# A change to a kernel

A Trainium2 kernel in Tile. Each change is traced through the code before it is run; then its result is given, and at the end why.

## The inputs

From the reference program:

~~~python
D_MODEL = 1024
BATCH = 1
SEQ = 256
DEPTH = 2
MEM_LEN = 256
D_RG = 1024
RG_BLOCKS = 4
RG_BLOCK = D_RG // RG_BLOCKS
RG_C = 8.0
CONV_W = 4
D_ML = 1024
ML_HEADS = 4
ML_HEAD_DIM = D_ML // ML_HEADS
ML_CHUNK = 128
D_XA = 1024
XA_HEADS = 4
XA_HEAD_DIM = D_XA // XA_HEADS
N_BRANCH = 3
N_IN = 2 * D_RG + 2 * D_ML + 2 * ML_HEADS + D_XA + N_BRANCH * D_MODEL
D_FF = 3584
N_EXPERTS = 8
TOP_K = 2
MOE_BLOCK = 128
N_DENSE = (DEPTH + 1) // 2
N_MOE = DEPTH // 2
EPS = 1e-6
DEPTH_2 = 1
GRID_W = 64
DILATED_GROUPS = ((128, 1), (512, 4), (2048, 16))
N_GROUPS_A = len(DILATED_GROUPS)
HEADS_PER_GROUP_A = 8
HEAD_DIM_A = 64
N_HEADS_A = N_GROUPS_A * HEADS_PER_GROUP_A
GROUP_WIDTH_A = HEADS_PER_GROUP_A * HEAD_DIM_A
A_QKV_WIDTH = 3 * N_HEADS_A * HEAD_DIM_A
BAND_BLK = 64
N_HEADS_B = 8
N_KV_B = 2
GQA_GROUP_B = N_HEADS_B // N_KV_B
HEAD_DIM_B = 128
B_Q_WIDTH = N_HEADS_B * HEAD_DIM_B
B_KV_WIDTH = N_KV_B * HEAD_DIM_B
ROPE_THETA = 10000.0
Q_BLOCK = 128
N_BRANCHES = 2
def setup_inputs(seed=0):
    out = dict(first_inputs(seed))
    for name, value in second_inputs(seed + 1).items():
        if name != "x":
            out[name + "_2"] = value
    return out
def setup_inputs(seed=0):
    import zlib
    import numpy as np
    out = dict(_drawn_inputs(seed))
    spreads = {}
    factors = {'rg_b_a': 8.0,
     'rg_b_x': 4.617,
     'ml_b_i': 64.0,
     'mem_norm_g': 7.066,
     'mix_norm_2': 6.999,
     'b_gate_2': 8.0,
     'q_norm_2': 8.0,
     'k_norm_2': 8.0,
     'ffn2_norm_2': 2.901}
    for name, (base, spread) in spreads.items():
        noise = np.random.default_rng([zlib.crc32(name.encode()), seed]).standard_normal(out[name].shape)
        drawn = base * np.exp(spread * noise) if base else spread * noise
        out[name] = jnp.asarray(drawn.astype(out[name].dtype))
    for name, factor in factors.items():
        out[name] = (out[name] * factor).astype(out[name].dtype)
    return out
~~~

## The kernel

This version passes the check below. Parts that the changes do not touch are left out, as marked.

~~~python
import math
from contextlib import ExitStack
import numpy as np
import concourse.bass as bass
import concourse.tile as tile
from concourse import mybir
F32 = mybir.dt.float32
F32R = mybir.dt.float32r
I32 = mybir.dt.int32
U32 = mybir.dt.uint32
AF = mybir.ActivationFunctionType
OP = mybir.AluOpType
# ... lines 13 to 17 left out
DK = D // P
# ... lines 19 to 66 left out
    at, n = {}, 0
# ... lines 68 to 72 left out
        at[name] = n
# ... lines 74 to 77 left out
    at, n = {}, 0
    for name, w in CST:
        at[name] = (n, w)
# ... lines 81 to 83 left out
    at, n = _cst_index()
# ... lines 85 to 104 left out
def layout(x):
# ... lines 106 to 110 left out
    a["mem"] = fm(f["mem"][0])
    a["cst"], a["rope"] = _constants()
    at, n = _prm_index()
# ... lines 114 to 196 left out
class Kernel:
# ... lines 198 to 200 left out
        self.stream = ctx.enter_context(tc.tile_pool(name="stream", bufs=1))
# ... lines 202 to 210 left out
    def t2k(self, dt=F32):
        return self.act.tile([P, 512], dt, name=self.name("a"), tag="a", bufs=A_BUFS)
    def t4k(self, dt):
        return self.act.tile([P, 2, 512], dt, name=self.name("d"), tag="d", bufs=D_BUFS)
    def pair(self):
        return HL(self.t4k(F32R))
    def half(self, key):
        t = self.open.pop(key, None)
        if t is None:
            t = self.open[key] = self.t4k(F32)
            return t[:, 0, :]
        return t[:, 1, :]
# ... lines 223 to 226 left out
    def run(self, steps, small=False, before=lambda i, j: None):
# ... lines 228 to 245 left out
        def do_split():
# ... lines 247 to 249 left out
            for s in parts(ns):
                if small:
                    t = self.t2k()
# ... lines 253 to 281 left out
    def mm3(self, out, lh, ll, rh, rl, first, last):
        mm = self.nc.tensor.matmul
        mm(out, lh, rh, start=first, stop=False)
        mm(out, lh, rl, start=False, stop=False)
        mm(out, ll, rh, start=False, stop=last)
    def tt(self, out, a, b, op=OP.mult):
        self.nc.vector.tensor_tensor(out=out, in0=a, in1=b, op=op)
    def stt(self, out, a, s, b, op0, op1):
        return self.nc.vector.scalar_tensor_tensor(out, a, s, b, op0=op0, op1=op1)
    def ts(self, out, a, s1, s2=None, op0=OP.mult, op1=None):
# ... lines 292 to 297 left out
    def split(self, src, hi, lo, scale=None):
# ... lines 299 to 301 left out
        else:
            self.actf(hi, src, AF.Identity, scale=scale)
            self.stt(lo, src, scale, hi.bitcast(F32), OP.mult, OP.subtract)
    def split_pair(self, src, hi, lo, scales):
# ... lines 306 to 308 left out
        for s, c in zip(halves, scales):
            self.stt(lo[:, s], src[:, s], c, hi.bitcast(F32)[:, s], OP.mult, OP.subtract)
    def two(self):
        return self.t2k(F32R), self.t2k(F32R)
    def split2k(self, src, scale=None, pair=False):
        x = self.pair() if pair else self.two()
        self.split(src, *x, scale)
        return x
    def rsqrt(self, src, n, scale):
# ... lines 318 to 320 left out
        self.ts(v, src, scale, EPS, OP.mult, OP.add)
        self.ts(ti, v.bitcast(I32), 1, None, OP.logical_shift_right)
        self.ts(vh, v, -0.5)
        self.ts(ti, ti, -1.0, float(0x5F3759DF), OP.mult, OP.add)
        cur = ti.bitcast(F32)
        for _ in range(3):
            self.tt(a, cur, cur)
            self.tt(a, a, vh)
            self.stt(y, a, 1.5, cur, OP.add, OP.mult)
# ... lines 330 to 356 left out
    def zmm(self, w, x, nk=DK):
        hi, lo = w
        p = self.psum()
        for k in range(nk):
            for m in range(2):
                o = k * 256 + m * P
                self.mm3(p[:, m * T:(m + 1) * T], hi[:, o:o + P], lo[:, o:o + P],
                         self.fx(x, k, 0), self.fx(x, k, 1), k == 0 and m == 0, k == nk - 1 and m == 1)
        return p
# ... lines 366 to 379 left out
    def zfold(self, w, x, out, nk=DK):
        ps = [self.psum() for _ in range(2)]
        self.wide(w, x, [(p, m) for m, p in enumerate(ps)], nk)
        for m, p in enumerate(ps):
            o = out[:, m * T:(m + 1) * T]
            self.nc.scalar.copy(o, p[:, T:])
            self.tt(o, p[:, :T], o, OP.add)
        return out
# ... lines 388 to 403 left out
    def prm(self, name, l=None, i=0, n=1, half=False):
        at = self.prm_at[name if l is None else (name, l)]
        return (self.prmh_t if half else self.prm_t)[:, at + i:at + i + n]
# ... lines 407 to 409 left out
    def setup(self):
# ... lines 411 to 415 left out
        self.memt = [self.half("mem") for _ in range(4)]
# ... lines 417 to 431 left out
    def late_setup(self):
# ... lines 433 to 449 left out
        z = self.t2k()
        nc.vector.memset(z, 0.0)
        nc.scalar.copy(z[:, 0:P], self.ident)
        nc.scalar.copy(z[:, T + P:], self.ident)
        nc.scalar.copy(self.pad, z.rearrange("p (a t) -> p a t", a=2))
        self.softplus()
    def log1p_exp_neg(self, e, out, tmp):
        s, s2 = tmp
        self.ts(s, e, 2.0, None, OP.add)
        self.nc.vector.reciprocal(s, s)
        self.tt(s, s, e)
        self.tt(s2, s, s)
        self.ts(out, s2, 1.0 / 17, 1.0 / 15, OP.mult, OP.add)
        for c in (13, 11, 9, 7, 5, 3, 1):
            self.tt(out, out, s2)
            self.ts(out, out, 1.0 / c, None, OP.add)
        self.stt(out, out, 2.0, s, OP.mult, OP.mult)
    def softplus(self):
        lam = self.cst.tile([P, 16], F32, name="lam")
        self.nc.sync.dma_start(lam, self.A["lam"])
        e, a, b, o = (self.cst.tile([P, 16], F32, name=f"sp{i}") for i in range(4))
        self.actf(e, lam, AF.Abs)
        self.actf(e, e, AF.Exp, scale=-1.0)
        self.log1p_exp_neg(e, o, (a, b))
        self.ts(a, lam, -1.0, 0.0, OP.mult, OP.max)
        self.tt(o, o, a, OP.add)
        self.m2sp = self.cst.tile([P, 16], F32, name="m2sp")
        self.m4sp = self.cst.tile([P, 16], F32, name="m4sp")
        self.ts(self.m2sp, o, -2.0)
        self.ts(self.m4sp, o, -4.0)
    def norm_scaled(self, g, rs):
        hs = []
        for j in range(4):
            t = self.t2k()
            self.tt(t.rearrange("p (k t) -> p k t", k=2), self.X_pair(j), rs[:, None, :].to_broadcast([P, 2, T]))
            hs.append(self.pair())
            self.split_pair(t, *hs[j], [g[:, 2 * j + m:2 * j + m + 1] for m in range(2)])
        return hs
    def X_pair(self, j):
        return self.Xt[j]
    def xm(self, m):
        return self.Xt[m // 2][:, m % 2, :]
    def new_acc(self):
        self.acc = self.t1k()
        return self.acc
    def normalized(self, es, sums):
        r = self.small(len(es))
        self.nc.vector.reciprocal(r, sums)
        for i, e in enumerate(es):
            self.ts(e, e, r[:, i:i + 1])
    def mixer(self, l):
        nc, A = self.nc, self.A
        S = {}
        steps = []
        def step(chunks, fn):
            return Step(chunks, fn)
        wz = lambda i, c: A[f"wz{l}"][4 * i + c]
        def mem_prep():
            g = self.prm("mem_norm_g", l, 0, 8)
            S["mem"] = [self.pair() for _ in range(4)]
            for j in range(4):
                self.split_pair(self.memt[j], *S["mem"][j], [g[:, 2 * j + m:2 * j + m + 1] for m in range(2)])
        def mem_sq():
            self.macc = self.t1k()
            for m in range(DK):
                self.sumsq(m, self.f2(self.memt, m), self.macc)
        def mem_norm():
            self.mcol = self.cst.tile([P, 2], F32, name="mcol")
            self.ts(self.mcol, self.rstd_cols(self.macc), 1.0)
        def mem_rows():
            self.mrow = self.cst.tile([P, T], F32, name="mrow")
            nc.scalar.copy(self.mrow, self.rows(self.mcol))
        def x_sq():
            for m in range(DK):
                self.norm_post(m)
        def x_cols():
            self.xcol = self.rstd_cols(self.acc)
        def x_rows():
            self.xrow = self.t1k()
            nc.scalar.copy(self.xrow, self.rows(self.xcol))
        def x_norm():
# ... lines 531 to 544 stand in the diff
                p = self.zmm_tok(w, S["mem"])
                S["mv", c] = self.two()
                self.split_pair(p, *S["mv", c], [self.mcol[:, t:t + 1] for t in range(2)])
# ... lines 548 to 554 stand in the diff
                g = self.zfold(w, S["h"], self.half("g"))
                for m in range(2):
                    s = slice(m * T, (m + 1) * T)
                    self.actf(g[:, s], g[:, s], AF.Tanh, scale=0.5,
                              bias=self.prm("b_merge", l, b * 8 + 2 * c + m, half=True))
                S["g", b, c] = g
            return step([wz(5 + b, c)], fn)
        def ogate(c):
            def fn(w):
                S["o", c] = self.zfold(w, S["h"], self.half("o"))
                self.actf(S["o", c], S["o", c], AF.Tanh, scale=0.5)
            return step([wz(3, c)], fn)
        def xs(h):
            def fn():
                qh, ql = S.pop(("mq", h))
                kh, kl = S.pop(("mk", h))
                p = self.psum()
                for t in range(2):
                    for d in range(2):
                        o = d * T + t * P
                        self.mm3(p[:, t * T:(t + 1) * T], qh[:, o:o + P], ql[:, o:o + P],
                                 kh[:, d * T:(d + 1) * T], kl[:, d * T:(d + 1) * T], d == 0, d == 1)
                mx, sm = self.small(2), self.small(2)
                nc.vector.tensor_reduce(mx, p.rearrange("p (t m) -> p t m", t=2), axis=AX.X, op=OP.max)
                self.ts(mx, mx, -1.0)
                e = self.t2k()
                for t in range(2):
                    s = slice(t * T, (t + 1) * T)
                    self.actf(e[:, s], p[:, s], AF.Exp, bias=mx[:, t:t + 1], accum_out=sm[:, t:t + 1])
                self.normalized([e[:, t * T:(t + 1) * T] for t in range(2)], sm)
                S["xe", h] = e
            return step([], fn)
        def xt(h):
            def fn():
                S["xp", h] = self.split2k(self.transposed(S.pop(("xe", h))))
            return step([], fn)
        def xv(h):
            def fn():
                ph, pl = S.pop(("xp", h))
                vh, vl = S.pop(("mv", h))
                p = self.psum()
                for d in range(2):
                    for t in range(2):
                        o = t * T + d * P
                        self.mm3(p[:, d * T:(d + 1) * T], vh[:, o:o + P], vl[:, o:o + P],
                                 ph[:, t * T:(t + 1) * T], pl[:, t * T:(t + 1) * T], t == 0, t == 1)
                S["yxa", h] = self.split2k(p, pair=True)
# ... lines 602 to 615 stand in the diff
            return step([A[f"wbr{l}"][4 * b + c]], fn)
        def conv(p, c, wn, bn):
            y = self.t2k()
            xs = [p[:, m * T:(m + 1) * T] for m in range(2)]
            os = [y[:, m * T:(m + 1) * T] for m in range(2)]
            for m in range(2):
                self.actf(os[m], xs[m], AF.Identity, scale=self.prm(wn, l, 4 * (2 * c + m) + 3),
                          bias=self.prm(bn, l, 2 * c + m))
            for d in range(1, 4):
                for m in range(2):
                    self.stt(os[m][:, d:], xs[m][:, :T - d], self.prm(wn, l, 4 * (2 * c + m) + 3 - d), os[m][:, d:],
                             OP.mult, OP.add)
            return y
        def uchunk(c):
            def fn(w):
                p = self.zmm(w, S["h"])
                uh, ul = S["u", c] = self.two()
                nc.scalar.copy(uh, p)
                y = conv(p, c, "conv_ml_w", "conv_ml_b")
                self.tt(ul, p, uh.bitcast(F32), OP.subtract)
                th = self.t2k()
                self.actf(th, y, AF.Tanh, scale=0.5)
                self.stt(y, th, 1.0, y, OP.add, OP.mult)
                S["c", c] = self.split2k(y)
            return step([wz(2, c)], fn)
        def axchunk(c):
            def fn(w):
                p = self.zmm(w, S["h"])
                y = conv(p, c, "conv_rg_w", "conv_rg_b")
                S["xc", c] = y
                S["xcs", c] = self.split2k(y)
            return step([wz(0, c)], fn)
        def ifgate():
            def fn(w):
                hi, lo = w
                p = self.psum()
                for k in range(DK):
                    o = slice(k * 8, k * 8 + 8)
                    self.mm3(p[:8, :T], hi[:, o], lo[:, o], self.fx(S["h"], k, 0), self.fx(S["h"], k, 1),
                             k == 0, k == DK - 1)
                S["if"] = self.t1k()
                nc.scalar.copy(S["if"][:8, :], p[:8, :T])
            return step([A[f"wif{l}"][0]], fn)
        def ifcols():
            def fn():
                x = S.pop("if")
                p = self.psum()
                for t in range(2):
                    nc.tensor.transpose(p[:, t * 8:t * 8 + 8], x[:8, t * P:(t + 1) * P], self.ident[:8, :8])
                z = self.small(16)
                for t in range(2):
                    self.tt(z[:, t * 8:t * 8 + 8], p[:, t * 8:t * 8 + 8], self.bif[:, l * 8:l * 8 + 8], OP.add)
                zv = z.rearrange("p (t g) -> p t g", t=2)
                ig, fg = zv[:, :, 0:4], zv[:, :, 4:8]
                w = self.small(40)
                v3 = lambda i: w[:, i * 8:i * 8 + 8].rearrange("p (t g) -> p t g", t=2)
                e, a, b, lf = (v3(i) for i in range(4))
                self.actf(e, fg, AF.Abs)
                self.actf(e, e, AF.Exp, scale=-1.0)
                self.log1p_exp_neg(e, lf, (a, b))
                self.stt(lf, fg, 0.0, lf, OP.min, OP.subtract)
                S["ig"], S["lf"] = ig, w[:, 24:32]
            return step([], fn)
        def ifcum():
            def fn():
                lf = S["lf"]
                p = self.psum()
                tri = self.c("tri")
                nc.tensor.matmul(p[:, 0:4], tri, lf[:, 0:4], start=True, stop=True)
                nc.tensor.matmul(p[:, 4:8], self.ones, lf[:, 0:4], start=True, stop=False)
                nc.tensor.matmul(p[:, 4:8], tri, lf[:, 4:8], start=False, stop=True)
                B, q = self.small(8), self.small(8)
                self.tt(B, p[:, :8], lf, OP.add)
                self.tt(q.rearrange("p (t g) -> p t g", t=2), S.pop("ig"), B.rearrange("p (t g) -> p t g", t=2),
                        OP.subtract)
                S["B"], S["ps"] = B, q
            return step([], fn)
        def ifrows():
            def fn():
                p = self.psum()
# ... lines 696 to 699 left out
                r = self.t2k()
                R, em = r[:4, :T], r[:4, T:]
                nc.vector.tensor_tensor_scan(R, self.ones4, p[:4, :T], 0.0, op0=OP.mult, op1=OP.max)
# ... lines 703 to 717 left out
        def mq(h):
            def fn(w):
# ... lines 720 to 722 left out
                for i, key in enumerate(("q", "k")):
# ... lines 724 to 730 left out
                    S[key, h] = self.split2k(p, 1.0 / 64 if i == 0 else None)
# ... lines 732 to 738 left out
                S["v", h] = self.split2k(p)
            return step([A[f"wml{l}"][h]], fn)
        def ms(h):
            def fn():
# ... lines 743 to 754 left out
                arg = self.t2k()
                cm = self.c("cmask")
                for t in range(2):
                    s = slice(t * T, (t + 1) * T)
                    self.stt(arg[:, s], p2[:, :T], S["ps"][:, t * 4 + h:t * 4 + h + 1], cm[:, s], OP.add, OP.min)
                self.actf(arg, arg, AF.Exp)
                self.tt(arg, arg, p)
                S["w", h] = (*self.split2k(arg), arg)
            return step([], fn)
        def mn(h):
            def fn():
# ... lines 766 to 779 left out
                self.stt(S["den", h], pd[:, :2], -1.0, S["em"].rearrange("p (t g) -> p t g", t=2)[:, :, h],
                         OP.mult, OP.max)
                self.tt(S["den", h], S["den", h], pd[:, :2], OP.max)
                nc.vector.reciprocal(S["den", h], S["den", h])
                y = self.t2k()
                self.stt(y, S.pop(("o", h)), 1.0, p, OP.add, OP.mult)
                S["y2", h] = y
                sq = self.t2k()
# ... lines 788 to 801 left out
        def mnorm(h):
            def fn():
                if True:
# ... lines 805 to 808 left out
                    S["yml", h] = self.pair()
                    self.split_pair(y, *S["yml", h], [self.prm("ml_norm_g", l, 2 * h + m, half=True) for m in range(2)])
            return step([], fn)
        def rgw(cc):
            def fn(w):
                hi, lo = w
                for bl in range(2):
# ... lines 816 to 818 left out
                    for g, bn in enumerate(("rg_b_a", "rg_b_x")):
# ... lines 820 to 826 left out
                        t = self.t2k()
                        for m in range(2):
                            s = slice(m * T, (m + 1) * T)
                            self.actf(t[:, s], p[:, s], AF.Tanh, scale=0.5,
                                      bias=self.prm(bn, l, 2 * j + m, half=True))
                        th.append(t)
                    tr, ti = th
                    E, t = self.t2k(), self.t2k()
# ... lines 835 to 840 left out
                    self.ts(E, E, 0.5, 0.5, OP.mult, OP.add)
                    self.stt(tr, t, -1.0, E, OP.add, OP.mult)
                    self.stt(E, tr, 2.0, E, OP.add, OP.mult)
                    x = S.pop(("xc", j))
                    self.stt(x, ti, 1.0, x, OP.add, OP.mult)
                    self.tt(x, x, E)
                    self.stt(E, t, 1.0, E, OP.add, OP.mult)
                    S["ab", j] = E, x
            return step([A[f"wrg{l}"][cc]], fn)
        def rgscan():
            def fn():
                for j in range(4):
                    self.actf(S["t", j], S["t", j], AF.Sqrt, scale=-1.0)
                for j in range(4):
# ... lines 855 to 857 left out
                    for m in range(2):
                        s = slice(m * T, (m + 1) * T)
                        nc.vector.tensor_tensor_scan(t[:, s], a[:, s], b[:, s], 0.0, op0=OP.mult, op1=OP.add)
                    S["hrg", j] = t
            return step([], fn)
        def aychunk(c):
            def fn(w):
                p = self.zmm(w, S["h"])
                y, q = self.t2k(), self.t2k()
                self.actf(q, p, AF.Square)
                nc.scalar.copy(y, p)
                self.ts(q, q, 0.044715, 1.0, OP.mult, OP.add)
                self.tt(q, q, y)
                self.actf(q, q, AF.Tanh, scale=GELU_C)
                self.stt(y, q, 1.0, y, OP.add, OP.mult)
                S["gel", c] = y
            return step([wz(1, c)], fn)
        def yrg(c):
            def fn():
                y = S.pop(("gel", c))
                self.stt(y, y, 0.5, S.pop(("hrg", c)), OP.mult, OP.mult)
                S["yrg", c] = self.split2k(y, pair=True)
# ... lines 880 to 888 left out
        def free_mem():
            S.pop("mem")
# ... lines 891 to 897 left out
        seq += [ifgate(),
                axchunk(0), xt(0), xs(1), qxa(2), xv(0), axchunk(1), xt(1), xs(2), qxa(3), xv(1),
                gate(2, 0), xt(2), rgw(0), xs(3), axchunk(2), xv(2), gate(2, 1), xt(3), axchunk(3), gate(2, 2),
                xv(3), ifcols(), gate(2, 3), rgw(1), branch(2, 0, "yxa", "first"), aychunk(0), ifcum(),
                branch(2, 1, "yxa", "first"), aychunk(1), rgscan(), branch(2, 2, "yxa", "first"), ifrows(),
                aychunk(2), branch(2, 3, "yxa", "first"), aychunk(3), yrg(0), yrg(1)]
        seq += [ogate(0), yrg(2), uchunk(0), yrg(3), gate(0, 0), ifem(),
                uchunk(1), mq(0), branch(0, 0, "yrg", "mid"), ogate(1), ms(0), mq(1), gate(0, 1),
                uchunk(2), mn(0), ms(1), branch(0, 1, "yrg", "mid"), ogate(2), mc(0), mq(2), mn(1), gate(0, 2),
                mnorm(0), uchunk(3), ms(2), mc(1), branch(0, 2, "yrg", "mid"), ogate(3), mq(3), mnorm(1), mn(2),
# ... lines 908 to 925 left out
    def ffn_post(self, g):
        S = {"h": []}
        def post(m):
            if m == 0:
                self.new_acc()
            if m % 2 == 0:
                S["h"].append(self.pair())
# ... lines 933 to 939 left out
    def ffn(self, name, nff, S, alpha, post):
# ... lines 941 to 950 left out
        def up(i, j):
            def fn(w):
                S["p", i, j] = self.zfold(w, S["h"], self.t2k())
# ... lines 954 to 956 left out
        def mid(j):
# ... lines 958 to 960 left out
            th = self.t2k()
# ... lines 962 to 964 left out
            self.stt(s, th, 1.0, s, OP.add, OP.mult)
            self.tt(s, s, u)
            H.append(self.split2k(s, 0.5, pair=True))
        nk = nff // P // 2
        def down(m, h):
            def fn(w):
                p, x = self.psum(), self.xm(m)
                self.wide(w, H, [(p, 0)], nk=nk, cols=P, koff=h * nk)
                for i in range(2):
                    self.stt(x, p[:, i * T:(i + 1) * T], alpha, x, OP.mult, OP.add)
# ... lines 975 to 986 left out
    def moe_post(self):
        S = {"xg": []}
        g = self.prm("norm_ffn_g", 1, 0, 8)
        def post(m):
            if m == 0:
                self.new_acc()
            if m % 2 == 0:
                S["xg"].append(self.half("xg"))
# ... lines 995 to 1014 left out
    def moe_route(self, S):
        nc = self.nc
        R = {}
# ... lines 1018 to 1024 left out
        mkr = self.cst.tile([P, 16], F32R, name="mk")
        mk = mkr.bitcast(F32)
# ... lines 1027 to 1029 left out
        for t in range(2):
            s = slice(8 * t, 8 * t + 8)
            self.stt(lt[:, s], p[:, s], rs[:, t:t + 1], self.rb, OP.mult, OP.add)
# ... lines 1033 to 1035 left out
        for t in range(2):
# ... lines 1037 to 1039 left out
            masked = self.stt(mkr[:, s], self.c("iota8"), i8f[:, a + 1:a + 2], m1[:, s], OP.is_equal, OP.add)
# ... lines 1041 to 1046 left out
        x = R["x"] = [[self.pair() for _ in range(2)] for _ in range(2)]
        def low(q, t):
            hi, lo = x[t][q]
            self.stt(lo, S["xT", q][t], rs[:, t:t + 1], hi.bitcast(F32), OP.mult, OP.subtract)
# ... lines 1051 to 1062 left out
        R["mk"] = mk
# ... lines 1064 to 1076 left out
        def gate(t):
# ... lines 1078 to 1085 left out
            self.ts(gm[:, s], m1[:, s], g1, None, OP.mult)
            self.tt(m2[:, s], mk[:, s], m1[:, s], OP.subtract)
            self.stt(gm[:, s], m2[:, s], g2, gm[:, s], OP.mult, OP.add)
        return R
    def moe_pass(self, R, base, tail=None):
        nc, A = self.nc, self.A
        S = {}
# ... lines 1093 to 1103 left out
        def prep(pr):
            def fn():
                sel = S["sel"] = self.t2k(F32R)
                pos, mk = R["pos"], R["mk"]
                io = self.c("iota")
                for t in range(2):
                    for j in range(2):
# ... lines 1111 to 1117 left out
                        self.ts(o, io, sh, mk[:, t * 8 + e:t * 8 + e + 1], OP.is_equal, OP.mult)
                xg = S["xn"] = [h for _ in range(DK // 2) for h in self.pair()]
# ... lines 1120 to 1146 left out
        def up(e, f, i, kh):
            def fn(w):
# ... lines 1149 to 1160 left out
                if kh == 1 and i == 0:
                    S["th"] = self.t2k()
                    self.actf(S["th"], p, AF.Tanh, scale=0.5)
                    self.stt(S["th"], S["th"], 1.0, p, OP.add, OP.mult)
# ... lines 1165 to 1169 left out
        def tr(e, f):
            def fn():
# ... lines 1172 to 1175 left out
                S["ht", e, f] = self.split2k(p, 0.5)
            return Step([], fn)
        def down(e, f, n):
            def fn(w):
# ... lines 1180 to 1188 left out
                if f == FFB - 1:
                    S["ys", e, n] = self.split2k(S.pop(("y", n)), S["gt", e])
# ... lines 1191 to 1240 left out
    def second_start(self):
        S = {"h": []}
# ... lines 1243 to 1245 left out
        def tail(c):
            if c == 0:
                S["x"] = [self.half("x") for _ in range(4)]
                S["acc"] = [self.t1k() for _ in range(2)]
            S["h"].append(self.pair())
# ... lines 1251 to 1281 left out
    def mixer2(self, S):
# ... lines 1283 to 1293 left out
        def scaled(p, t=None):
            t = self.t2k() if t is None else t
# ... lines 1296 to 1298 left out
        def scaled_tok(p, r=True):
# ... lines 1300 to 1302 left out
            else:
                x = self.half("v")
# ... lines 1305 to 1308 left out
        def qk(hp, g):
            def fn(w):
                p = scaled(self.zmm(w, S["h"]), self.half("qk") if g else None)
# ... lines 1312 to 1329 left out
        def ds(h):
            hp, off = h // 2, 64 * (h % 2)
            r = slice(off, off + 64)
            def fn():
                b = [self.t2k() for _ in range(2)]
# ... lines 1335 to 1357 left out
        def dt(h):
            def fn():
# ... lines 1360 to 1368 left out
                hi, lo = self.split2k(p0)
                t = self.t2k()
# ... lines 1371 to 1373 left out
        def dv(h):
            hp, off = h // 2, 64 * (h % 2)
            r = slice(off, off + 64)
            def fn():
# ... lines 1378 to 1391 left out
                if h % 4 == 0:
                    S["oa", hp // 2] = self.pair()
# ... lines 1394 to 1397 left out
        def rope(p, g):
            a, b = self.t2k(), self.t2k()
# ... lines 1400 to 1408 left out
        def gk():
            def fn(w):
                S["gk"], S["gksq"] = rope(scaled(self.zmm(w, S["h"])), self.prm("k_norm_2"))
# ... lines 1412 to 1419 left out
        def gk3():
            def fn():
# ... lines 1422 to 1425 left out
                S["gk"] = self.split2k(a)
# ... lines 1427 to 1431 left out
        def gq(c):
            def fn(w):
                a, S["gqsq", c] = rope(scaled(self.zmm(w, S["h"])), self.prm("q_norm_2"))
                S["gq", c] = self.split2k(a, pair=True)
# ... lines 1436 to 1444 left out
        def gs(h):
            c, j, hk = h // 2, h % 2, h // 4
            def fn():
# ... lines 1448 to 1457 left out
                self.stt(mx, mx, -1.0, sc, OP.mult, OP.mult)
                e = self.t2k()
# ... lines 1460 to 1466 left out
        def gt(h):
            def fn():
                S["gp", h] = self.split2k(self.transposed(S.pop(("ge", h))))
            return Step([], fn)
        def gpv(h):
            hk = h // 4
            def fn():
# ... lines 1474 to 1480 left out
                if h % 2 == 0:
                    S["ob", h // 2] = self.pair()
# ... lines 1483 to 1486 left out
        def gate(b, c):
            def fn(w):
                g = self.zfold(w, S["h"], self.half("g"))
                scaled(g, g)
                for m in range(2):
                    s = slice(m * T, (m + 1) * T)
                    self.actf(g[:, s], g[:, s], AF.Tanh, scale=0.5,
                              bias=self.prm("b_gate_2", None, b * 8 + 2 * c + m, half=True))
                S["g", b, c] = g
            return Step([win[24 + 4 * b + c]], fn)
        def branch(b, c):
            def fn(w):
                n = 4 if b == 0 else 8
                key = "oa" if b == 0 else "ob"
                p = self.zmm(w, [S[key, i] for i in range(n // 2)], nk=n)
                g = S.pop(("g", b, c))
                if b == 0:
                    S["mg", c] = self.half("mg")
                    self.stt(S["mg", c], g, 1.0, p, OP.add, OP.mult)
                else:
                    self.stt(g, g, 1.0, p, OP.add, OP.mult)
                    self.tt(g, S.pop(("mg", c)), g, OP.add)
                    S["mgs", c] = self.split2k(g, 0.5, pair=True)
# ... lines 1510 to 1531 left out
    def last_post(self, m):
        self.norm_post(m)
        if m == 0:
            self.y = [self.half("y") for _ in range(4)]
# ... lines 1536 to 1543 left out
    def load_mem(self, j):
        self.nc.sync.dma_start(self.memt[j].rearrange("p (k t) -> p k t", k=2), self.A["mem"][:, 2 * j:2 * j + 2, :])
    def reload_mem(self):
        self.memt = [self.half("mem") for _ in range(4)]
        for j in range(4):
            self.load_mem(j)
    def build(self, upto=99):
# ... lines 1551 to 1566 left out
        if upto > 3:
            R = {}
# ... lines 1569 to 1589 left out
        self.run(steps, before=self.first_loads)
# ... lines 1591 to 1615 left out
~~~

## The check

Each version is built for the chip and then run in the instruction-level simulator with its race detector on. The run must end, and the outputs must be finite and agree with the reference within bounds. A version can fail by a data race, a semaphore race, a deadlock, NaN or inf, wrong values, a read of memory that it has not written, or a refusal by the build. The simulator fills memory that was never written with NaN and refuses most reads of bytes that still belong to an earlier tile. Tile gives a tile its slot at its first write; tiles of one tag take their slots in the order in which the code first writes them, while other ready work may be reordered; a deadlock over slots is found when the kernel is built. The race detector takes semaphore waits and drains, with what follows from them, as order. Queue order serves between TensorE's matmuls and transposes, except in the row-tile case below; on another engine it does not order a compute instruction's write after an earlier compute instruction's read, whatever the distance. It also counts as data races, when nothing orders them, two engines on one PSUM bank and 32-partition quadrant, reads included; two matmuls from different row tiles of one tiling mode into one bank and quadrant; and two Pool instructions in which different Q7 cores both read or both write the same 16 partitions, the cores being counted from each operand's start partition. A wait on an engine's compute instruction covers its earlier compute instructions. Most reads of SBUF or PSUM bytes last written under another tensor's name are refused, padding included.

## Change 1, to the kernel above

~~~diff
--- before.py
+++ after.py
@@ -531,14 +531,14 @@
             S["h"] = self.norm_scaled(self.prm("norm_mix_g", l, 0, 8), self.xrow)
         def kvk(c):
             def fn(w):
-                S["mk", c] = self.zmm(w, S["mem"])
+                S["mk", c] = self.zfold(w, S["mem"], self.t2k())
             return Step([A[f"wkv{l}"][c]], fn, fine=l == 0 and c == 0)
         def kvk2(c):
             def fn():
-                p, t = S["mk", c], self.t2k()
-                self.tt(t.rearrange("p (m t) -> p m t", m=2), p.rearrange("p (m t) -> p m t", m=2),
+                t = S["mk", c]
+                self.tt(t.rearrange("p (m t) -> p m t", m=2), t.rearrange("p (m t) -> p m t", m=2),
                         self.mrow[:, None, :].to_broadcast([P, 2, T]))
-                S["mk", c] = self.split2k(t)
+                S["mk", c] = self.split2k(t, pair=True)
             return step([], fn)
         def kvv(c):
             def fn(w):
@@ -548,7 +548,7 @@
             return step([A[f"wkv{l}"][4 + c]], fn)
         def qxa(c):
             def fn(w):
-                S["mq", c] = self.split2k(self.zmm(w, S["h"]), 1.0 / 16)
+                S["mq", c] = self.split2k(self.zfold(w, S["h"], self.t2k()), 1.0 / 16)
             return step([wz(4, c)], fn)
         def gate(b, c):
             def fn(w):
@@ -602,14 +602,11 @@
             return step([], fn)
         def branch(b, c, key, how):
             def fn(w):
-                p = self.zmm(w, [S[key, i] for i in range(4)])
-                g = S.pop(("g", b, c))
+                t = self.zfold(w, [S[key, i] for i in range(4)], self.half("mg") if how == "first" else self.t2k())
+                self.stt(t, S.pop(("g", b, c)), 1.0, t, OP.add, OP.mult)
                 if how == "first":
-                    S["mg", c] = self.half("mg")
-                    self.stt(S["mg", c], g, 1.0, p, OP.add, OP.mult)
+                    S["mg", c] = t
                 else:
-                    t = self.t2k()
-                    self.stt(t, g, 1.0, p, OP.add, OP.mult)
                     self.tt(S["mg", c], S["mg", c], t, OP.add)
                     if how == "last":
                         S["mgs", c] = self.split2k(S["mg", c], 0.5, pair=True)
~~~

### Trace

1. The diff, hunk by hunk.
   - `kvk(c)`: `zmm` (one PSUM tile, kept in `S["mk", c]`) becomes `zfold` into `self.t2k()`. Touches two PSUM tiles and one tag "a" tile of [P, 512] fp32.
   - `kvk2(c)`: scales that "a" tile in place by `mrow`. The split now goes to a pair (one tag "d" tile) instead of two "a" tiles.
   - `qxa(c)`: `zfold` into an "a" tile, then the same split with scale 1/16.
   - `branch`: `zfold` into `half("mg")` for "first", otherwise into an "a" tile. The gate product is taken in place and the "mg" accumulation stays.

2. Is `zfold` the same product as `zmm`?
   - `zmm` issues `mm3` per k and m: w_hi·x_hi, w_hi·x_lo and w_lo·x_hi. Half m lands in `p[:, m * T:(m + 1) * T]`.
   - `zfold` takes two PSUM tiles, one per m. `wide` fills each, then `self.nc.scalar.copy(o, p[:, T:])` and `self.tt(o, p[:, :T], o, OP.add)` fold the two 256-column halves into `out[:, m * T:(m + 1) * T]`. For m=0 that is columns 0..255, for m=1 columns 256..511, the same feature layout as `zmm`.
   - The body of `wide` is left out. Its printed calls are `gate` and `ogate` on `S["h"]`, and `down` on `H`, with partial sums in both T-column halves. The fold is one fp32 addition, so only rounding can change.

3. Does every new x have the form that `wide` takes? The known good inputs are lists of pairs: `S["h"]` is built with `hs.append(self.pair())`.
   - kvk: `S["mem"] = [self.pair() for _ in range(4)]`, four pairs, eight k blocks.
   - qxa: `S["h"]`.
   - branch: `S["yxa", h] = self.split2k(p, pair=True)`, `S["yrg", c] = self.split2k(y, pair=True)` and `S["yml", h] = self.pair()`, four pairs each.

   The default `nk=DK` is D // P = 8 for a model width of 1024, which matches 4 pairs × 2. No input comes from `two()`, so the suspicion about form closes.

4. Are the weights in the layout that `wide` expects? `wz` chunks already go both to `zmm` (`aychunk`) and to `zfold` (`gate`, `ogate`), so one layout serves both there. For `wkv` and `wbr` the old code read them by `zmm` at `o = k * 256 + m * P`, the same layout as `wz` chunks read by `zmm`. The first kvk keeps `fine=l == 0 and c == 0`. How the splitting uses `fine` is left out; it is an argument of the step, and the written weight tiles are tracked by Tile, whichever order reads them.

5. kvk2 in place: `self.tt(t.rearrange(...), t.rearrange(...), self.mrow[:, None, :].to_broadcast([P, 2, T]))`.
   - Output and in0 are the same elements of [P, 2, 256]; in1 is a 256-column row repeated over m. Columns m·256+t are scaled by `mrow[t]`, as before.
   - A write exactly over its own input has no shift. The overlap hazard that the Trainium skill gives for VectorE concerns partially overlapping single-source operands in a 2-port mode; a two-tensor operation has no such mode.
   - Both SBUF inputs start at partition 0, so the different-quadrant hang does not apply.
   - Writers of t: both `zfold` halves fill columns 0..511, in the earlier step kvk(c). Nothing is read unwritten.

6. The pair for mk: `xs` does `kh, kl = S.pop(("mk", h))`. Pairs are unpacked the same way elsewhere (`self.split(src, *x, scale)`, `hi, lo = x[t][q]`). Then `kh[:, d * T:(d + 1) * T]` needs a [P, 512] F32R view, which is one half of the [P, 2, 512] tile. The matmul moving operand is 256 contiguous columns. Legal, and the values are the same.

7. qxa: with a scale, `split` runs `self.actf(hi, src, AF.Identity, scale=scale)` and then `self.stt(lo, src, scale, hi.bitcast(F32), OP.mult, OP.subtract)`. The source moves from PSUM to SBUF, which both engines read. The source starts at partition 0 beside hi. The scale 1/16 is exact, so lo is still the remainder.

8. branch: `self.stt(t, S.pop(("g", b, c)), 1.0, t, OP.add, OP.mult)` gives (g + 1)·t, which equals the former (g + 1)·p. Output equals in1 element for element.
   - "first": t is the "mg" half and is stored.
   - "mid" and "last": `self.tt(S["mg", c], S["mg", c], t, OP.add)` as before, then the split for "last".
   - For c=0 `half("mg")` opens a "d" tile and returns plane 0; c=1 returns plane 1; c=2 and c=3 use a second tile. It is called once per "first" branch, so pairing is unchanged. Each ScalarE copy writes its half of the plane before the DVE add reads that half.

9. PSUM hazards: ScalarE reads `p[:, T:]` and VectorE reads `p[:, :T]` of one bank. Could they collide? The add takes `o`, which the copy writes, so a true dependency orders copy before add. The next matmul into that slot waits for the tile's release. The two m tiles are separate PSUM tiles. Closed by `self.tt(o, p[:, :T], o, OP.add)`.

10. Could PSUM slots deadlock? Each `zfold` takes two and its own copies and adds release them within the step, so no later code is needed. kvk formerly kept a PSUM tile until kvk2; that hold is gone. The pool size is left out, but `gate` and `ogate` already take two at a time among the same steps.

11. Could "a" slots deadlock? The build can fail if more tiles are live in code order than `A_BUFS`.
    - Old: four mk entries hold 8 "a" tiles until `xs`.
    - New: none after kvk2; one t per kvk held until its kvk2, plus one passing t in each qxa.
    - At qxa(3), after xs(1), heads 2 and 3 formerly held 4 "a" tiles and now hold 0, against one added t.
    - While kvk runs, a t replaces the former PSUM hold; kvk2 formerly took t plus two there.
    - In branch "mid" the t exists as before, only written a little earlier.

    If kvk steps run ahead of kvk2, at most four t are live against the former eight. Pressure falls over most of the mixer.

12. Could "d" slots deadlock? `D_BUFS` is left out, so only a comparison is possible.
    - Mem stage upper count: memt 2 (four halves) + mem 4 + h 4 + mk 4 = 14, fewer where memt is done.
    - During attention, with mem popped: h 4, and mk shrinks by one before each yxa pair appears, so mk + yxa never exceeds 4; gates up to 2 tiles and mg 2 bring about 12.
    - The same pool serves the FFN: `H.append(self.split2k(s, 0.5, pair=True))` makes 3584/256 = 14 pairs, which `down` reads half at a time. While the last one is made, the 4 pairs of `S["h"]` may still be held; if no `down` step runs before that, 14 is certain and up to 18 is possible.

    The new count does not exceed the 14 that the passing code must hold, unless the unseen opening order adds gate halves to a still-live memt. No excess is shown.

13. Weighing. Layout, operand legality, first writes and PSUM order all close. The riskiest new access is the four mk pairs in tag "d" beside mem, memt and h. The remaining risk is a slot deadlock from an unseen order or count. The forecast is that the version passes.

Verdict before the run: it passes the check (chance of passing: 84 in 100).

### Result

The version passed the check. It also gave the right result on a Trainium2 chip.

## Why change 1 passed

A near version deadlocked:

~~~text
DeadlockException: Deadlock detected!
Tile a_112_795 (needed by I-797, InstTensorScalarPtr from kernel.py::290) is waiting for a slot of tag 'a' of pool 'act' (bufs=18); all of that tag's slots are held by a_103_743, a_104_744, a_108_755, a_111_794, a_64_404, a_65_405, a_66_409, a_67_410, a_72_468, a_73_469, a_82_503, a_83_504, a_84_508, a_85_509, a_90_567, a_91_568, a_97_682, a_98_683.
Tile wh_171_1171 (needed by I-1173, InstTensorCopy from kernel.py::256) is waiting for a slot of tag 'wh' of pool 'stream' (bufs=3); all of that tag's slots are held by wh_131_904, wh_146_1005, wh_156_1070.
[cut]
~~~

From that version to this one:

~~~diff
--- before.py
+++ after.py
@@ -539,5 +539,5 @@
                 self.tt(t.rearrange("p (m t) -> p m t", m=2), t.rearrange("p (m t) -> p m t", m=2),
                         self.mrow[:, None, :].to_broadcast([P, 2, T]))
-                S["mk", c] = self.split2k(t)
+                S["mk", c] = self.split2k(t, pair=True)
             return step([], fn)
         def kvv(c):
~~~

The tightest place is tag "a", which the message gives as `bufs=18`. The change adds one "a" tile to `qxa`: `self.zfold(w, S["h"], self.t2k())` stays live while `split2k` writes hi and lo. `S["mk", c] = self.split2k(t, pair=True)` pays for it: each mk entry sits in one "d" tile until `xs` pops it, so four entries release eight "a" slots.

The near version differs only in that line. Its message shows the eighteen holders as eight adjacent-number pairs plus a_108_755 and a_111_794. The waiter a_112_795 is first written by `stt`. Likely a_108 is the `qxa` tile, 109 and 110 the two PSUM tiles of `zfold`, a_111 hi and a_112 lo: a nineteenth slot is needed, and the lo write must precede the release of a_108. The message does not say which pairs are mk. Without the extra tile the same point would hold eighteen, which fits (not run). The wh wait is likely a consequence: the stuck steps keep their weight tiles.

The rule, from the check's statement of Tile, is that first writes of one tag keep code order, so no release that waits for a later "a" tile can come first. The "d" room is shown by the run, since the value of `D_BUFS` is left out.

The trace in hindsight. The forecast was right, and step 11 decided it: "none after kvk2" for mk in "a". Its instance is wrong: "At qxa(3), after xs(1), heads 2 and 3 formerly held 4". The printed sequence has `xs(2), qxa(3)`, so only head 3 remains there, 2 tiles; 4 fits `qxa(2)`. Step 2's "Its printed calls are" omits `up` and the later `gate`, which also use `zfold`. Step 13 put the riskiest place in tag "d"; the near run shows "a" was the one short by a slot. Steps 2, 4, 10, 11 and 12 rested on left-out lines: `wide`, the PSUM pool, the bufs, the opening sequence and, for step 12's "14 is certain", the order of the `ffn` steps. The pass settles the layout and slot doubts.

To carry over. When a step gains a scratch tile that lives through a split, count the tag's long-lived tiles at that step's last first-write, and check whether moving one of them to another tag pays for it there.
